# A change to a kernel

A Trainium2 kernel in raw Bass. Each change is traced through the code before it is run; then its result is given, and at the end why.

## The inputs

From the reference program:

~~~python
D_MODEL = 1024
BATCH = 1
SEQ = 256
DEPTH = 2
HEAD_DIM = 64
POOL_WINDOWS = (2, 4, 8, 16)
POOL_GROUPS = 4
POOL_GROUP_DIM = 64
POOL_WIDTH = POOL_GROUPS * POOL_GROUP_DIM
DIFF_HEADS = 4
DIFF_V_DIM = 2 * HEAD_DIM
DIFF_QK_WIDTH = DIFF_HEADS * 2 * HEAD_DIM
DIFF_WIDTH = DIFF_HEADS * DIFF_V_DIM
SB_HEADS = 4
SB_WIDTH = SB_HEADS * HEAD_DIM
FOX_HEADS = 4
FOX_WIDTH = FOX_HEADS * HEAD_DIM
N_BRANCHES = 4
BRANCH_WIDTHS = (POOL_WIDTH, DIFF_WIDTH, SB_WIDTH, FOX_WIDTH)
MIX_WIDTH = POOL_WIDTH + DIFF_WIDTH + SB_WIDTH + FOX_WIDTH
IN_SPLITS = (POOL_WIDTH,
             DIFF_QK_WIDTH, DIFF_QK_WIDTH, DIFF_WIDTH,
             SB_WIDTH, SB_WIDTH, SB_WIDTH,
             FOX_WIDTH, FOX_WIDTH, FOX_WIDTH, FOX_HEADS,
             N_BRANCHES * D_MODEL)
D_IN = sum(IN_SPLITS)
D_FF = -(-(8 * D_MODEL) // (3 * 256)) * 256
Q_BLOCK = 128
ROPE_THETA = 10000.0
NORM_EPS = 1e-6
kernel_name = 'hybrid_gated_parallel_mixers'
_drawn_inputs = setup_inputs
def setup_inputs(seed: int = 0) -> dict:
    key = jax.random.key(seed)
    ks = jax.random.split(key, 22)
    branch_row_scale = jnp.concatenate(
        [jnp.full((w,), w ** -0.5, jnp.float32) for w in BRANCH_WIDTHS])[:, None]
    return {
        'x': _normal(ks[0], (BATCH, SEQ, D_MODEL), 1.0),
        'attn_norm': 1.0 + _normal(ks[1], (DEPTH, D_MODEL), 0.02),
        'ffn_norm': 1.0 + _normal(ks[2], (DEPTH, D_MODEL), 0.02),
        'w_in': _normal(ks[3], (DEPTH, D_MODEL, D_IN), D_MODEL ** -0.5),
        'b_gate': _normal(ks[4], (DEPTH, N_BRANCHES, D_MODEL), 0.1),
        'b_forget': 3.0 + _normal(ks[5], (DEPTH, FOX_HEADS), 0.5),
        'pool_w': _normal(ks[6], (DEPTH, POOL_GROUPS, POOL_GROUP_DIM, POOL_GROUP_DIM), POOL_GROUP_DIM ** -0.5),
        'pool_scale': 1.0 + _normal(ks[7], (DEPTH, POOL_WIDTH), 0.02),
        'diff_q_norm': 1.0 + _normal(ks[8], (DEPTH, HEAD_DIM), 0.02),
        'diff_k_norm': 1.0 + _normal(ks[9], (DEPTH, HEAD_DIM), 0.02),
        'diff_subln': 1.0 + _normal(ks[10], (DEPTH, DIFF_V_DIM), 0.02),
        'lam_q1': _normal(ks[11], (DEPTH, HEAD_DIM), 0.1),
        'lam_k1': _normal(ks[12], (DEPTH, HEAD_DIM), 0.1),
        'lam_q2': _normal(ks[13], (DEPTH, HEAD_DIM), 0.1),
        'lam_k2': _normal(ks[14], (DEPTH, HEAD_DIM), 0.1),
        'fox_q_norm': 1.0 + _normal(ks[15], (DEPTH, HEAD_DIM), 0.02),
        'fox_k_norm': 1.0 + _normal(ks[16], (DEPTH, HEAD_DIM), 0.02),
        'w_branch': _normal(ks[17], (DEPTH, MIX_WIDTH, D_MODEL), 1.0) * branch_row_scale,
        'w_out': _normal(ks[18], (DEPTH, D_MODEL, D_MODEL), D_MODEL ** -0.5),
        'w_ffn_up': _normal(ks[19], (DEPTH, D_MODEL, 2 * D_FF), D_MODEL ** -0.5),
        'w_ffn_down': _normal(ks[20], (DEPTH, D_FF, D_MODEL), D_FF ** -0.5),
    }
def setup_inputs(seed=0):
    import zlib
    import numpy as np
    out = dict(_drawn_inputs(seed))
    spreads = {}
    factors = {'ffn_norm': 3.148,
     'pool_scale': 4.962,
     'diff_q_norm': 5.343,
     'diff_k_norm': 5.142,
     'diff_subln': 5.259,
     'lam_q1': 2.732,
     'lam_q2': 2.81,
     'lam_k2': 2.675,
     'fox_q_norm': 8.0,
     'fox_k_norm': 8.0}
    for name, (base, spread) in spreads.items():
        noise = np.random.default_rng([zlib.crc32(name.encode()), seed]).standard_normal(out[name].shape)
        drawn = base * np.exp(spread * noise) if base else spread * noise
        out[name] = __import__('jax').numpy.asarray(drawn.astype(out[name].dtype))
    for name, factor in factors.items():
        out[name] = (out[name] * factor).astype(out[name].dtype)
    return out
~~~

## The kernel

This version passes the check below. Parts that the changes do not touch are left out, as marked.

~~~python
import math
from contextlib import ExitStack
import numpy as np
import concourse.bass as bass
from concourse import mybir
F32 = mybir.dt.float32
F32R = mybir.dt.float32r
BF16 = mybir.dt.bfloat16
I32 = mybir.dt.int32
ALU = mybir.AluOpType
ACT = mybir.ActivationFunctionType
AX_X = mybir.AxisListType.X
P = 128
TT = 2
SEQ = TT * P
DEPTH = 2
D = 1024
KD = D // P
HD = 64
NC = 512
# ... lines 21 to 70 left out
U = len(UNITS)
# ... lines 72 to 88 left out
def timetable(*entries):
    table = {}
    for slot, stage, *args in entries:
# ... lines 92 to 102 stand in the diff
BIAS_AT = [G0 + 1 + 4 * g for g in range(8)]
PE_MID = {0: [("tr_norm", "attn", 1, 0), ("tr_norm", "attn", 1, 1)],
# ... lines 105 to 108 left out
def stage_parts(stage, *args):
    if stage == "tr_norm":
        which, t, b = args
        return [((stage, which, t, b), "ABTO"[2 * t + b])]
    if stage == "tr_qk":
        return [((stage, args[0], t), QK_BANKS[args[0]][t]) for t in range(TT)]
    if stage == "tr_ss":
# ... lines 116 to 122 stand in the diff
    if stage == "scores":
        kind, h = args
        return [((stage, kind, h), "AB")]
# ... lines 126 to 130 left out
STAGE_EVENTS = [e for e, _ in stage_parts(*PE_NEXT)]
# ... lines 132 to 134 left out
QUAD = 32
NQUAD = P // QUAD
FF_BLOCKS = [4] * NPAIR + [2]
FF_DONE = [FIRST[("ffu", _p)] + 4 for _p in range(NPAIR)] + [LAST["fflast"] + 1]
FF_TURN = [_u + 1 for _u in FF_DONE[:-1]] + [FF_DONE[-1] + 4]
TURN_AT = {"dq": 16, "fox": 33, "diff": 48}
# ... lines 141 to 147 stand in the diff
        SPREAD_AT.setdefault(_u, []).append((_s, _way))
for _s, _at in PROBS_AT.items():
    for _u, _way in zip(_at, ("probs_out", "probs_back")):
        SPREAD_AT.setdefault(_u, []).append((_s, _way))
for _p, _u in enumerate(FF_TURN):
    for _a in range(NQUAD):
# ... lines 154 to 175 stand in the diff
    (41, "maxima", "fox", 0), (41, "pv_evac", "diff", 2), (41, "softmax", "fox", 0), (41, "probs_turn", "fox", 0),
    (44, "gate", 3), (45, "pv_evac", "diff", 3), (46, "diff_norm"), (46, "turn", "diff"), (47, "maxima", "fox", 1),
    (48, "softmax", "fox", 1), (48, "probs_turn", "fox", 1), (49, "gate", 4), (49, "pool_evac_b"), (52, "gate", 5),
# ... lines 179 to 222 left out
def constant_blocks():
    q = np.arange(P)
    key, col = q[:, None], q[None, :]
    blocks = {}
    blocks["ident"] = np.eye(P)
# ... lines 228 to 234 stand in the diff
    ang = np.arange(SEQ, dtype=np.float32)[:, None] * inv[None, :]
    cos, sin = np.cos(ang), np.sin(ang)
    cc = np.concatenate([cos, cos], 1).reshape(TT, P, HD)
    ss = np.concatenate([-sin, sin], 1).reshape(TT, P, HD)
# ... lines 239 to 241 left out
    blocks["lam"] = np.tile(np.array(lam), (P, 1))
    blocks["one_minus_lam"] = np.tile(1.0 - np.array(lam), (P, 1))
# ... lines 244 to 250 left out
def build(nc, x, attn_norm, ffn_norm, w_in, b_gate, w_branch, w_out, w_ffn_up, w_ffn_down, consts, params, turned_x, out):
# ... lines 252 to 258 left out
    with ExitStack() as ctx:
        def sb(name, shape, dt=F32, stack=ctx, align=32):
            return stack.enter_context(nc.sbuf_tensor(name, shape, dt, align_bytes=align))
        event_order, more_in_first = {}, {}
        first_norm = {("norm", "attn", t, b): 4 * (b + 1) for t in range(TT) for b in range(2)}
        def signal(name, events, more=0):
            events = list(events)
            semaphore = ctx.enter_context(nc.semaphore(name))
            event_order[id(semaphore)] = {e: i + 1 for i, e in enumerate(events)}
            more_in_first[id(semaphore)] = more
            assert len(event_order[id(semaphore)]) == len(events)
            return semaphore
        def nth(semaphore, layer, event):
            order_in_layer = event_order[id(semaphore)]
            if layer == 0 and event in first_norm:
                return first_norm[event]
            return layer * len(order_in_layer) + order_in_layer[event] + more_in_first[id(semaphore)]
        def sem(name):
            return ctx.enter_context(nc.semaphore(name))
# ... lines 278 to 281 left out
        hT = [sb("hT_hi", [P, KD, SEQ], F32R, align=LINE), sb("hT_lo", [P, KD, SEQ], F32R, align=LINE)]
# ... lines 283 to 289 stand in the diff
        lamv = parameters[:, 4 * HD:8 * HD].rearrange("p (n d) -> p n d", n=4)
# ... lines 291 to 306 left out
        mixing = ExitStack()
        oT = [sb("oT_hi", [P, 10, SEQ], F32R, mixing, LINE), sb("oT_lo", [P, 10, SEQ], F32R, mixing, LINE)]
        queries = [sb(f"queries_{part}", [P, 4, SEQ], F32R, mixing, LINE) for part in ("hi", "lo")]
# ... lines 310 to 318 stand in the diff
        o_d = sb("o_d", [P, TT, 4, P], F32, mixing)
        v_s = sb("v_s", [P, TT, 256], F32, mixing)
# ... lines 321 to 325 left out
        forgetsT = {"fq": queries[0][:, 2, :], "fk": keys[0][:, 2, :]}
        sb1 = sb("sb1", [P, 2, 384], F32, mixing)
        sb2 = sb("sb2", [P, 2, 384], F32, mixing)
# ... lines 329 to 334 stand in the diff
        ffn_area = ExitStack()
        aT = [sb("aT_hi", [P, KF, SEQ], F32R, ffn_area, LINE), sb("aT_lo", [P, KF, SEQ], F32R, ffn_area, LINE)]
        ffn_area.close()
        def scratch(t, n, width=512):
            return wide[:, t, 2048 + n * 512:2048 + n * 512 + width]
        XN, TA, TB, SQ = range(4)
# ... lines 341 to 347 stand in the diff
        def hn(t):
            return wide[:, t, 0:D]
        gain_row = {"ffn": wide[:, 0, D:2 * D], "attn": wide[:, 1, D:2 * D]}
# ... lines 351 to 358 left out
        normed_place = (quads(wide[:, 0, 0:D]), quads(wide[:, 1, 0:D]))
        unused = (quads(o_d[:, :, :, :].rearrange("p t h d -> p (t h d)")), quads(probs_room[:, 0:D]))
        def turning(stage):
# ... lines 362 to 370 stand in the diff
        def spread_columns(stage, t, blocks):
            return turning(stage)[1][:, :, t, blocks[0]:blocks[1], :].rearrange("p g k q -> p k g q")
        def by_quads(part, blocks, t):
# ... lines 374 to 378 left out
        def c(name):
            a, w = ccol[name]
            return con[:, a:a + w]
        bulk = ctx.enter_context(nc.psum_tensor("bulk", [P, 2, TT, NC], F32))
        bankAB = ctx.enter_context(nc.psum_tensor("bankAB", [P, 2, NC], F32))
        bankT = ctx.enter_context(nc.psum_tensor("bankT", [P, NC], F32))
        bankO = ctx.enter_context(nc.psum_tensor("bankO", [P, NC], F32))
        bank = {"A": bankAB[:, 0, :], "B": bankAB[:, 1, :], "T": bankT[:, :], "O": bankO[:, :]}
# ... lines 387 to 394 left out
        stage_done = signal("stage_done", STAGE_EVENTS, -2 * TT)
        lhs_hi = signal("lhs_hi", evac_events(ACT_ORDER), KD - 2 - 2 * TT)
        lhs_lo = signal("lhs_lo", evac_events(DVE_ORDER), KD - 2 * TT)
# ... lines 398 to 409 left out
        act_step, vec_step, pool_step = sem("act_step"), sem("vec_step"), sem("pool_step")
# ... lines 411 to 414 left out
        u_ready = signal("u_ready", range(TT))
        forget_in = signal("forget_in", range(TT))
# ... lines 417 to 419 left out
        turned = [(w, t) for w in ("dq", "dk") for t in range(TT)] + ["fq", "fk"]
        qkT_ready = signal("qkT_ready", turned)
        forgetsT_ready = signal("forgetsT_ready", ["both"])
        qkT_hi = signal("qkT_hi", turned)
# ... lines 424 to 433 stand in the diff
        maxed = signal("maxed", jobs)
        exped = signal("exped", jobs)
        probs_ready = signal("probs_ready", jobs)
# ... lines 437 to 457 left out
        block_turned = signal("block_turned", turned_stages)
# ... lines 459 to 470 stand in the diff
            else:
                engine.wait_ge(block_spread, 16 * NQUAD * NQUAD * nth(block_spread, layer, stage))
        def wait_probs(engine, layer, job):
            engine.wait_ge(probs_back, 16 * NQUAD * nth(probs_back, layer, job))
        def rows_to_dram(engine, layer, stage):
            if layer:
                wait_spread(engine, layer - 1, stage)
            engine.wait_ge(block_turned, nth(block_turned, layer, stage))
            engine.dma_start(dram_rows[stage].rearrange("a r b x -> (a r) b x"),
                             turning(stage)[0].rearrange("p b t k q -> p b (t k q)")).then_inc(rows_out, 16)
        def rows_from_dram(engine, layer, stage):
            engine.wait_ge(rows_out, 16 * nth(rows_out, layer, stage))
# ... lines 483 to 485 left out
        def probs_to_dram(engine, layer, job):
            if layer:
                wait_probs(engine, layer - 1, job)
            engine.wait_ge(probs_turned, nth(probs_turned, layer, job))
            engine.dma_start(dram_probs[job].rearrange("a r b x -> (a r) b x"),
                             probs_turning[job].rearrange("p (b x) -> p b x", b=NQUAD)).then_inc(probs_out, 16)
# ... lines 492 to 497 stand in the diff
            for b in range(NQUAD):
                engine.dma_start(probs_spread[job][b * QUAD:(b + 1) * QUAD, :].rearrange("p (a x) -> p a x", a=NQUAD),
                                 dram_probs[job][:, :, b, :].rearrange("a r x -> r a x")).then_inc(probs_back, 16)
        def wait_item(engine, layer, name, t):
            if t == 0 and name in EARLY:
                engine.wait_ge(early_done, nth(early_done, layer, name))
            else:
                engine.wait_ge(unit_done, nth(unit_done, layer, LAST[name]))
# ... lines 506 to 515 left out
        def _(sp):
            filled = [0] * RAW
            def load_unit(g):
# ... lines 519 to 523 left out
                rows = weights[matrix][layer, k * P:(k + 2) * P, :].rearrange("(k p) n -> p k n", p=P)
# ... lines 525 to 539 left out
            tiles = w_in[0, 2 * P:4 * P, OFF["dq"]:OFF["dq"] + NC].rearrange("(k p) n -> k p n", p=P)
# ... lines 541 to 610 left out
            def count_step():
                steps[0] += 1
                return steps[0]
# ... lines 614 to 676 left out
        def _(act):
            steps = [0]
            def count_step():
                steps[0] += 1
                return steps[0]
# ... lines 682 to 735 left out
            def qk_evac(layer, which):
# ... lines 737 to 745 left out
            def pool_evac_a(layer):
                act.wait_ge(stage_done, nth(stage_done, layer, ("pool_a",)))
                act.activation(pooledT, bank["T"].rearrange("p (n q) -> p n q", n=2), ACT.Copy).then_inc(pooled, 1)
            def pool_evac_b(layer):
# ... lines 750 to 752 left out
            def ss(layer):
                act.wait_ge(y_ready["attn"], nth(y_ready["attn"], layer, "y"))
                for t in range(TT):
                    wait_item(act, layer, "ss", t)
                    src = item_bank(layer, ITEM_AT["ss"], t)
                    act.activation(scratch(t, SQ), src, ACT.Copy, scale=y_attn[:, t:t + 1]).then_inc(ss_staged, 1)
            def ss_evac(layer):
                for t in range(TT):
                    act.wait_ge(stage_done, nth(stage_done, layer, ("tr_ss", t)))
                    src = bank["TO"[t]].rearrange("p (k q) -> p k q", k=4)
# ... lines 763 to 768 stand in the diff
                        .then_inc(v_ready, 1)
            def pf(layer):
                for t in range(TT):
# ... lines 772 to 790 stand in the diff
            def svfq(layer):
                act.wait_ge(normed, nth(normed, layer, ("dk", 1)))
                fox_staged(layer, "fq", "svfq", 256, v_s)
            def fkfv(layer):
                fox_staged(layer, "fk", "fkfv", 0, v_f)
            def fox_evac(layer, which):
                wait_spread(act, layer, "fox")
                at = 2 * ("fq", "fk").index(which)
                for t in range(TT):
                    last = act.activation(by_quads(qT[which][0], (0, 2), t), spread_columns("fox", t, (at, at + 2)), ACT.Copy)
                last.then_inc(qkT_hi, 1)
            def forget_evac(layer):
# ... lines 803 to 805 left out
            def softmax(layer, kind, h):
# ... lines 807 to 809 left out
                for b, m in (("A", 0), ("B", 1)):
                    act.activation(expd[:, m, P:P + SEQ], bank[b][:, P:P + SEQ], ACT.Exp, bias=nmx[:, m:m + 1],
                                   accum_out=den[:, m:m + 1])
                    last = act.activation(expd[:, m, 0:P], bank[b][:, 0:P], ACT.Exp, bias=nmx[:, 2 + m:3 + m],
                                          accum_out=den[:, 2 + m:3 + m])
                last.then_inc(exped, 1)
            def probs_evac(layer, kind, h):
# ... lines 817 to 826 left out
            def diff_evac(layer, t):
                wait_spread(act, layer, "diff")
                lhs_part(layer, ("diff", t), by_quads(oT[0], (2, 6), t), spread_columns("diff", t, (0, 4)), gsub)
            def sigmoid(layer, n, t):
# ... lines 831 to 833 left out
            def merged_evac(layer, j):
# ... lines 835 to 838 left out
            def ff_gate(layer, p):
# ... lines 840 to 842 left out
                for t in range(TT):
# ... lines 844 to 846 left out
                    act.activation(ff_tmp(t, p, width), item_bank(layer, ITEM_AT[item], t)[:, 0:width],
                                   ACT.Sigmoid, scale=y_ffn[:, t:t + 1]).then_inc(ff_sig, 1)
            def act_evac(layer, p):
                wait_spread(act, layer, ("act", p))
                for t in range(TT):
                    lhs_part(layer, ("act", p, t), by_quads(aT[0], act_blocks(p), t), spread_columns(("act", p), t, (0, FF_BLOCKS[p])))
# ... lines 853 to 866 stand in the diff
            act.dma_start(raw[:, 0, 0, :], w_in[0, 0:P, OFF["dq"]:OFF["dq"] + NC]).then_inc(first_tile_loaded[0], 16)
            act.dma_start(raw[:, 0, 1, :], w_in[0, P:2 * P, OFF["dq"]:OFF["dq"] + NC]).then_inc(raw_loaded[0], 16)
            act.preload_act_table_set("natural_log_exp_and_others")
            for u in range(2):
# ... lines 871 to 874 left out
                act.activation(w_hi[:, u, 0, :], raw[:, u, 0, :], ACT.Copy).then_inc(first_tile_ready, 1)
                loaded[u] += 16
                act.wait_ge(raw_loaded[u], loaded[u])
                act.activation(w_hi[:, u, 1, :], raw[:, u, 1, :], ACT.Copy).then_inc(hi_ready, 1)
# ... lines 879 to 900 left out
        def _(vec):
            steps = [0]
            def count_step():
                steps[0] += 1
                return steps[0]
# ... lines 906 to 1016 left out
            def fox_forget(layer):
# ... lines 1018 to 1027 left out
            def cum_evac(layer):
                vec.wait_ge(stage_done, nth(stage_done, layer, ("cum",)))
# ... lines 1030 to 1032 left out
                vec.wait_ge(vec_step, count_step())
                vec.tensor_tensor(low.bitcast(F32R), cumulated, high, ALU.subtract).then_inc(vec_step, 1)
                vec.wait_ge(vec_step, count_step())
                vec.tensor_scalar(forgets["fk"][:, :, :, 2:4], forgets["fq"][:, :, :, 0:2], -1.0, None, ALU.mult) \
                    .then_inc(forget_out, 1)
            def pool_evac_b(layer):
                vec.wait_ge(lhs_hi, nth(lhs_hi, layer, ("pool", 1)))
# ... lines 1040 to 1053 stand in the diff
                    high, low = (by_quads(part, (0, 4), t) for part in qT[which])
                    if which in TURN_AT:
# ... lines 1056 to 1058 left out
                    vec.tensor_tensor(low, src, high.bitcast(F32), ALU.subtract).then_inc(qkT_ready, 1)
            def fox_evac(layer, which):
                vec.wait_ge(qkT_hi, nth(qkT_hi, layer, which))
                at = 2 * ("fq", "fk").index(which)
                for t in range(TT):
                    high, low = (by_quads(part, (0, 2), t) for part in qT[which])
                    last = vec.tensor_tensor(low, spread_columns("fox", t, (at, at + 2)), high.bitcast(F32), ALU.subtract)
                last.then_inc(qkT_ready, 1)
            def ss_evac(layer):
# ... lines 1068 to 1075 left out
            def sb_evac(layer, pair):
                lhs_rest(layer, ("sb", pair), oT[1][:, 6 + pair, :], bank["O"][:, 0:SEQ], oT[0][:, 6 + pair, :])
            def maxima(layer, kind, h):
# ... lines 1079 to 1105 left out
                        vec.tensor_scalar(probs_of["fox"][i][:, P:P + SEQ], expd[:, i, P:P + SEQ], r[:, i:i + 1], None, ALU.mult)
                        last = vec.tensor_scalar(probs_of["fox"][i][:, 0:P], expd[:, i, 0:P],
                                                 r[:, 2 + i:3 + i], None, ALU.mult)
# ... lines 1109 to 1112 left out
                    vec.tensor_copy(o_d[:, :, h, :], bank["O"][:, 0:SEQ].rearrange("p (t d) -> p t d", t=TT)) \
# ... lines 1114 to 1148 left out
                    vec.scalar_tensor_tensor(out=wide[:, t, g * NC:(g + 1) * NC], in0=item_bank(layer, ITEM_AT[("gate", g)], t),
                                             scalar=y_attn[:, t:t + 1], in1=bias[:, g % 2, :], op0=ALU.mult,
                                             op1=ALU.add).then_inc(gate_ready, 1)
# ... lines 1152 to 1177 left out
            def turn_blocks(layer, stage, ready, event, source):
                vec.wait_ge(ready, nth(ready, layer, event))
                turned, _, blocks = turning(stage)
                for t in range(TT):
                    last = vec.transpose(turned[:, :, t, 0:blocks, :].rearrange("p g k q -> p k g q"),
                                         source(t).rearrange("p (k g q) -> p k g q", g=NQUAD, q=QUAD))
                last.then_inc(block_turned, 1)
            def turn(layer, stage):
# ... lines 1186 to 1191 left out
            def probs_turn(layer, kind, h):
# ... lines 1193 to 1195 left out
                elif layer:
                    vec.wait_ge(probs_out, 16 * nth(probs_out, layer - 1, jobs[-1]))
                n = len(probs_of[kind])
                turned = probs_turning[kind, h].rearrange("p (g i k q) -> p i k g q", g=NQUAD, i=n, k=3)
                for i in range(n):
                    last = vec.transpose(turned[:, i, :, :, :], probs_of[kind][i].rearrange("p (k g q) -> p k g q", g=NQUAD, q=QUAD))
                last.then_inc(probs_turned, 1)
            def act_turn(layer, p):
                turn_blocks(layer, ("act", p), ff_ready, (p, 1), lambda t: ff_act(t, p, FF_BLOCKS[p] * P))
            def act_evac(layer, p):
                for t in range(TT):
                    lhs_rest(layer, ("act", p, t), by_quads(aT[1], act_blocks(p), t),
                             spread_columns(("act", p), t, (0, FF_BLOCKS[p])), by_quads(aT[0], act_blocks(p), t))
# ... lines 1209 to 1222 stand in the diff
                    vec.wait_ge(first_tile_hi, k + 1)
                else:
                    vec.wait_ge(lhs_hi, k - 1)
                vec.scalar_tensor_tensor(out=hT[1][:, k, :], in0=first_x[:, k, :], scalar=first_gain[:, k:k + 1],
                                         in1=hT[0][:, k, :].bitcast(F32), op0=ALU.mult, op1=ALU.subtract).then_inc(lhs_lo, 1)
# ... lines 1228 to 1236 left out
            for g in range(DEPTH * U):
                layer, u = divmod(g, U)
                if g == FIRST["dk"]:
# ... lines 1240 to 1248 stand in the diff
                        continue
# ... lines 1250 to 1258 left out
            vec.tensor_tensor(xs, item_bank(DEPTH - 1, ITEM_AT[("down", 1)], 1), xs, ALU.add).then_inc(vec_step, 1)
            vec.wait_ge(vec_step, count_step())
# ... lines 1261 to 1265 left out
        def _(pe):
            identity = c("ident")
            last_read = {b: None for b in "ABTO"}
            def take(banks, *freed):
                for b in banks:
                    if last_read[b] is not None:
                        sig, layer, event = last_read[b]
                        pe.wait_ge(sig, nth(sig, layer, event))
                    last_read[b] = freed
# ... lines 1275 to 1278 left out
            def product_pair(halves, start, stop):
                for a_part, b_part in ((0, 0), (0, 1), (1, 0)):
                    for dst, a, b in halves:
                        ins = pe.matmul(dst, a[a_part], b[b_part], start=start and a_part + b_part == 0,
                                        stop=stop and a_part == 1, skip_group_check=True)
                return ins
# ... lines 1285 to 1314 left out
            def cum(layer):
                pe.wait_ge(forget_out, nth(forget_out, layer, "softplus"))
                take("T", forget_out, layer, "aug")
                sp = fg[:, 4, :]
# ... lines 1319 to 1321 left out
            def pool_a(layer):
# ... lines 1323 to 1332 left out
                ins.then_inc(stage_done, 1)
            def pool_b(layer):
                pe.wait_ge(pooled, nth(pooled, layer, "pooled"))
                take("T", lhs_lo, layer, ("pool", 1))
                for pr in range(2):
                    ins = pe.matmul(bank["T"][:, pr * SEQ:(pr + 1) * SEQ], poolw[:, pr, :], pooledT[:, pr, :],
                                    start=(pr == 0), stop=True, skip_group_check=True)
                ins.then_inc(stage_done, 1)
            def sb_scores(layer, pair):
# ... lines 1342 to 1377 stand in the diff
                pe.wait_ge(masks_ready, 1)
                q, k = ("dq", "dk") if kind == "diff" else ("fq", "fk")
# ... lines 1380 to 1384 left out
                rows = [slice(i * HD, (i + 1) * HD) for i in range(2)]
# ... lines 1386 to 1397 left out
                for i in range(2):
                    b = bank["AB"[i]]
                    diagonal = b.rearrange("p (k q) -> p k q", k=4)[:, 0:3:2, :]
# ... lines 1401 to 1403 left out
            def pv(layer, kind, h):
# ... lines 1405 to 1413 left out
                else:
                    wait_probs(pe, layer, (kind, h))
                    blocks = probs_blocks((kind, h))
# ... lines 1417 to 1421 left out
                    for i, (o, v) in enumerate(halves):
                        ins = pe.matmul(o[:, P:SEQ], v_f[:, 1, v], blocks[:, i, 2, :, :], start=False, stop=True,
                                        skip_group_check=True)
                ins.then_inc(stage_done, 1)
            def tr_merged(layer, j):
                for t in range(TT):
                    pe.wait_ge(merged_ready, nth(merged_ready, layer, (j, t)))
                    name = ("AB", "TO")[j][t]
                    take(name, lhs_lo, layer, ("merged", j, t))
                    for k in range(4):
# ... lines 1432 to 1438 stand in the diff
                if kind == "branch":
                    event = (("pool", k) if k < 2 else ("diff", t) if k < 6 else ("sb", k - 6) if k < 8 else ("fox", k - 8))
# ... lines 1441 to 1609 left out
~~~

## The check

Each version is built for the chip and then run in the instruction-level simulator with its race detector on. The run must end, and the outputs must be finite and agree with the reference within bounds. A version can fail by a data race, a semaphore race, a deadlock, NaN or inf, wrong values, a read of memory that it has not written, or a refusal by the build. The simulator fills memory that was never written with NaN and refuses most reads of bytes that still belong to an earlier tile.

## Change 1, to the kernel above

~~~diff
--- before.py
+++ after.py
@@ -92,11 +92,11 @@
         table.setdefault(slot, []).append((stage, *args))
     return table
 MIXING_PE = [
-    (9, "tr_ss"), (14, "sb_scores", 0), (18, "sb_sums", 0), (20, "sb_out", 0), (20, "sb_scores", 1), (23, "sb_sums", 1),
-    (24, "tr_qk", "dk"), (25, "sb_out", 1), (25, "scores", "diff", 0), (30, "scores", "diff", 1), (35, "cum"),
-    (35, "scores", "diff", 2), (35, "pv", "diff", 0), (37, "scores", "diff", 3), (37, "tr_forget"), (42, "pv", "diff", 1),
-    (42, "scores", "fox", 0), (42, "pv", "diff", 2), (45, "pv", "diff", 3), (45, "pool_a"), (47, "scores", "fox", 1),
-    (47, "pool_b"), (56, "pv", "fox", 0), (56, "pv", "fox", 1), (68, "tr_merged", 0), (73, "tr_merged", 1)]
+    (9, "tr_ss"), (14, "sb_scores", 0), (20, "sb_scores", 1), (24, "tr_qk", "dk"), (25, "sb_out", 0),
+    (25, "scores", "diff", 0), (30, "sb_out", 1), (30, "scores", "diff", 1), (35, "cum"), (35, "scores", "diff", 2),
+    (35, "pv", "diff", 0), (37, "scores", "diff", 3), (37, "tr_forget"), (42, "pv", "diff", 1), (42, "scores", "fox", 0),
+    (42, "pv", "diff", 2), (45, "pv", "diff", 3), (45, "pool_a"), (47, "scores", "fox", 1), (47, "pool_b"),
+    (56, "pv", "fox", 0), (56, "pv", "fox", 1), (68, "tr_merged", 0), (73, "tr_merged", 1)]
 _PE = [(0, "tr_norm", "attn", 0, 1)] + MIXING_PE + [(F0, "tr_norm", "ffn", 0, 1)]
 _PE.sort(key=lambda e: e[0])
 PE_TIMETABLE = timetable(*_PE)
@@ -116,7 +116,7 @@
         return [((stage, t), "TO"[t]) for t in range(TT)]
     if stage in ("cum", "pool_a", "pool_b", "tr_forget"):
         return [((stage,), "T")]
-    if stage in ("sb_scores", "sb_sums"):
+    if stage == "sb_scores":
         return [((stage, args[0]), "AB")]
     if stage == "sb_out":
         return [((stage, args[0]), "O")]
@@ -141,7 +141,8 @@
 SPREAD_AT = {}
 ROWS_AT = {"dq": (20, 20), "fox": (36, 37), "diff": (50, 51)}
 BY_DRAM = tuple(ROWS_AT)
-PROBS_AT = {("diff", 0): (31, 32), ("diff", 1): (35, 36), ("diff", 2): (40, 41), ("diff", 3): (42, 43), ("fox", 0): (45, 47),
+STICKS = [("sb", pair) for pair in range(2)]
+PROBS_AT = {("sb", 0): (23, 24), ("sb", 1): (26, 27), ("diff", 0): (31, 32), ("diff", 1): (35, 36), ("diff", 2): (40, 41), ("diff", 3): (42, 43), ("fox", 0): (45, 47),
             ("fox", 1): (51, 52)}
 for _s, _at in ROWS_AT.items():
     for _u, _way in zip(_at, ("out", "back")):
@@ -154,22 +155,22 @@
         SPREAD_AT.setdefault(_u + AHEAD + _a, []).append((("act", _p), _a))
 EARLY = [name for g, size in GROUPS.items() for name, last in LAST.items() if g <= last < g + size]
 MIXING_ACT = [
-    (4, "qk_norm", "dq"), (8, "ss"), (10, "ss_evac"), (11, "lambda_sums"), (14, "qk_norm", "dk"), (14, "sb_logs", 0),
-    (14, "sb_split", 0), (16, "sb_weights", 0), (19, "svfq"), (20, "sb_logs", 1), (21, "sb_split", 1), (21, "sb_evac", 0),
-    (21, "fkfv"), (22, "sb_weights", 1), (23, "qk_evac", "dq"), (24, "qk_evac", "dk"), (25, "sb_evac", 1), (25, "dv"),
-    (27, "softmax", "diff", 0), (30, "pf"), (30, "fox_forget"), (32, "softmax", "diff", 1), (34, "probs_evac", "diff", 0),
-    (36, "softmax", "diff", 2), (37, "forget_evac"), (38, "softmax", "diff", 3), (39, "fox_evac", "fq"),
-    (39, "fox_evac", "fk"), (41, "probs_evac", "diff", 1), (42, "probs_evac", "diff", 2), (42, "softmax", "fox", 0),
-    (44, "probs_evac", "diff", 3), (46, "pool_evac_a"), (46, "sigmoid", 0, 0), (48, "softmax", "fox", 1),
-    (48, "sigmoid", 0, 1), (48, "sigmoid", 1, 0), (48, "sigmoid", 1, 1), (49, "pool_evac_b"), (53, "sigmoid", 2, 1),
-    (53, "sigmoid", 2, 0), (55, "diff_evac", 1), (55, "diff_evac", 0), (56, "pv_evac", "fox", 0), (56, "pv_evac", "fox", 1),
-    (60, "sigmoid", 3, 0), (61, "sigmoid", 3, 1), (69, "merged_evac", 0), (72, "merged_evac", 1)]
+    (4, "qk_norm", "dq"), (8, "ss"), (10, "ss_evac"), (11, "lambda_sums"), (14, "qk_norm", "dk"), (14, "sb_breaks", 0),
+    (19, "svfq"), (20, "sb_breaks", 1), (21, "fkfv"), (23, "qk_evac", "dq"), (24, "qk_evac", "dk"), (25, "dv"),
+    (26, "sb_evac", 0), (27, "softmax", "diff", 0), (30, "pf"), (30, "fox_forget"), (31, "sb_evac", 1),
+    (32, "softmax", "diff", 1), (34, "probs_evac", "diff", 0), (36, "softmax", "diff", 2), (37, "forget_evac"),
+    (38, "softmax", "diff", 3), (39, "fox_evac", "fq"), (39, "fox_evac", "fk"), (41, "probs_evac", "diff", 1),
+    (42, "probs_evac", "diff", 2), (42, "softmax", "fox", 0), (44, "probs_evac", "diff", 3), (46, "pool_evac_a"),
+    (46, "sigmoid", 0, 0), (48, "softmax", "fox", 1), (48, "sigmoid", 0, 1), (48, "sigmoid", 1, 0), (48, "sigmoid", 1, 1),
+    (49, "pool_evac_b"), (53, "sigmoid", 2, 1), (53, "sigmoid", 2, 0), (55, "diff_evac", 1), (55, "diff_evac", 0),
+    (56, "pv_evac", "fox", 0), (56, "pv_evac", "fox", 1), (60, "sigmoid", 3, 0), (61, "sigmoid", 3, 1), (69, "merged_evac", 0),
+    (72, "merged_evac", 1)]
 MIXING_DVE = [
     (3, "qk_sums", "dq"), (5, "row_mean"), (5, "qk_norm", "dq"), (7, "lambda_sums"), (7, "ss_evac"), (10, "lambdas"),
-    (14, "qk_norm", "dk"), (14, "sb_mask", 0), (14, "sb_split", 0), (16, "turn", "dq"), (19, "sb_mask", 1),
-    (20, "sb_split", 1), (22, "sb_evac", 0), (23, "qk_evac", "dq"), (24, "qk_evac", "dk"), (25, "sb_evac", 1),
-    (25, "maxima", "diff", 0), (27, "softmax", "diff", 0), (27, "probs_turn", "diff", 0), (29, "pf"), (29, "fox_norm"),
-    (29, "fox_forget"), (30, "maxima", "diff", 1), (32, "softmax", "diff", 1), (32, "probs_turn", "diff", 1), (32, "gate", 0),
+    (14, "qk_norm", "dk"), (16, "turn", "dq"), (19, "sb_weights", 0), (19, "sb_turn", 0), (22, "sb_weights", 1),
+    (22, "sb_turn", 1), (23, "qk_evac", "dq"), (24, "qk_evac", "dk"), (25, "maxima", "diff", 0), (26, "sb_evac", 0),
+    (27, "softmax", "diff", 0), (27, "probs_turn", "diff", 0), (29, "pf"), (29, "fox_norm"), (29, "fox_forget"),
+    (30, "maxima", "diff", 1), (31, "sb_evac", 1), (32, "softmax", "diff", 1), (32, "probs_turn", "diff", 1), (32, "gate", 0),
     (32, "cum_evac"), (33, "maxima", "diff", 2), (33, "turn", "fox"), (36, "pv_evac", "diff", 0), (36, "gate", 1),
     (37, "softmax", "diff", 2), (37, "probs_turn", "diff", 2), (37, "maxima", "diff", 3), (39, "softmax", "diff", 3),
     (39, "probs_turn", "diff", 3), (39, "fox_evac", "fq"), (39, "fox_evac", "fk"), (40, "gate", 2), (41, "pv_evac", "diff", 1),
@@ -228,7 +229,6 @@
     blocks["causal"] = np.where(col > key, NEG, 0.0)
     blocks["strict_neg"] = np.where(key >= col, NEG, 0.0)
     blocks["minus_upto"] = (key <= col) * -1.0
-    blocks["minus_from"] = (key >= col) * -1.0
     blocks["minus_ones"] = -np.ones((P, P))
     half = HD // 2
     inv = np.float32(10000.0) ** (-np.arange(half, dtype=np.float32) / np.float32(half))
@@ -283,7 +283,6 @@
         wide = sb("wide", [P, TT, 4 * D])
         con = sb("con", [P, ncol])
         masks = sb("masks", [P, 3, P], BF16)
-        sums = sb("sums", [P, 2, P], F32R)
         bias = sb("bias", [P, 2, NC])
         parameters = sb("parameters", [P, NPARAM])
         gains = parameters[:, 0:4 * HD].rearrange("p (n d) -> p n d", n=4)
@@ -310,9 +309,6 @@
         keys = [sb(f"keys_{part}", [P, 4, SEQ], F32R, mixing) for part in ("hi", "lo")]
         qT = {"dq": queries, "dk": keys, "fq": queries, "fk": keys}
         sT = keys
-        sticks = ExitStack()
-        softplus = [sb(f"softplus_{part}", [P, 2, 384], F32R, sticks) for part in ("hi", "lo")]
-        sticks.close()
         v_d = sb("v_d", [P, TT, 512], F32, mixing)
         fox_gained = sb("fox_gained", [P, TT, 512], F32, mixing)
         foxes = {"fq": fox_gained[:, :, 0:256], "fk": fox_gained[:, :, 256:512]}
@@ -329,6 +325,7 @@
         expd = sb2
         probs_room = sb("probs_room", [P, 1152], F32, mixing)
         probs_diff = probs_room[:, 0:384]
+        stays, breaks = sb1, sb2
         probs_of = {"diff": [probs_diff[:, :]], "fox": [sb1[:, 0, :], sb1[:, 1, :]]}
         probsT = probs_room[:, 384:1152].rearrange("p (i q) -> p i q", i=2)
         mixing.close()
@@ -341,7 +338,7 @@
         def xn(which, t):
             at, width = {"dq": (2048, 512), "dk": (0, 512), "fq": (512, 256), "fk": (768, 256), "fox": (512, 512)}[which]
             return wide[:, t, at:at + width]
-        pool_u = [v_s[:, t, :] for t in range(TT)]
+        pool_u = [wide[:, 1, 3072 + 256 * t:3072 + 256 * (t + 1)] for t in range(TT)]
         pooledT = foxes["fq"][:, :, :]
         first_gain = wide[:, 0, 0:KD]
         first_x = wide[:, 0, KD:KD + KD * SEQ].rearrange("p (k q) -> p k q", k=KD)
@@ -362,9 +359,13 @@
             kind = stage if isinstance(stage, str) else stage[0]
             blocks = FF_BLOCKS[stage[1]] if kind == "act" else 4
             return (*{"act": normed_place, "dq": unused, "diff": late, "merged": late}.get(kind, early), blocks)
-        probs_turning = {**{("diff", h): wide[:, 0, 3072 + 384 * (h % 2):3456 + 384 * (h % 2)] for h in range(4)},
+        flat = {"v_d": v_d[:, :, :].rearrange("p t d -> p (t d)"), "o_d": o_d[:, :, :, :].rearrange("p t h d -> p (t h d)"),
+                "fox_gained": fox_gained[:, :, :].rearrange("p t d -> p (t d)")}
+        probs_turning = {("sb", 0): flat["v_d"][:, 0:768], ("sb", 1): flat["o_d"][:, 0:768],
+                         **{("diff", h): wide[:, 0, 3072 + 384 * (h % 2):3456 + 384 * (h % 2)] for h in range(4)},
                          **{("fox", p): wide[:, 0, 3072:3840] for p in range(2)}}
-        probs_spread = {**{("diff", h): wide[:, h % 2, 2048:2432] for h in range(4)},
+        probs_spread = {("sb", 0): flat["fox_gained"][:, 0:768], ("sb", 1): probs_room[:, 384:1152],
+                        **{("diff", h): wide[:, h % 2, 2048:2432] for h in range(4)},
                         ("fox", 0): wide[:, 1, 3072:3840], ("fox", 1): probs_room[:, 384:1152]}
         def probs_blocks(job):
             return probs_spread[job].rearrange("p (g i k q) -> p i k g q", g=NQUAD, i=1 if job[0] == "diff" else 2, k=3)
@@ -424,10 +425,7 @@
         sT_hi = signal("sT_hi", range(TT))
         ss_staged = signal("ss_staged", range(TT))
         sT_ready = signal("sT_ready", range(TT))
-        sb_ln = signal("sb_ln", range(2))
-        sb_sp = signal("sb_sp", range(2))
-        sb_hi = signal("sb_hi", range(2))
-        sb_lo = signal("sb_lo", range(2))
+        sb_broken = signal("sb_broken", range(2))
         sb_w = signal("sb_w", range(2))
         v_ready = signal("v_ready", [(v, t) for v in ("sv", "fv", "dv") for t in range(TT)])
         jobs = JOBS
@@ -459,12 +457,12 @@
         block_spread = signal("block_spread", spread_stages)
         rows_out = signal("rows_out", BY_DRAM)
         rows_back = signal("rows_back", BY_DRAM)
-        probs_turned = signal("probs_turned", jobs)
-        probs_out = signal("probs_out", jobs)
-        probs_back = signal("probs_back", jobs)
+        probs_turned = signal("probs_turned", STICKS + jobs)
+        probs_out = signal("probs_out", STICKS + jobs)
+        probs_back = signal("probs_back", STICKS + jobs)
         dram_rows = {stage: nc.dram_tensor(f"rows_{stage}", (NQUAD, QUAD, NQUAD, 2 * D // 8), F32, kind="Internal").ap() for stage in BY_DRAM}
         dram_probs = {(kind, h): nc.dram_tensor(f"probs_{kind}{h}", (NQUAD, QUAD, NQUAD, (1 if kind == "diff" else 2) * 96), F32, kind="Internal").ap()
-                      for kind, h in jobs}
+                      for kind, h in STICKS + jobs}
         def wait_spread(engine, layer, stage):
             if stage in BY_DRAM:
                 engine.wait_ge(rows_back, 16 * NQUAD * nth(rows_back, layer, stage))
@@ -492,6 +490,8 @@
         def probs_from_dram(engine, layer, job):
             if job in (("diff", 2), ("diff", 3)):
                 engine.wait_ge(probsT_ready, nth(probsT_ready, layer, job[1] - 2))
+            if job == ("fox", 0):
+                engine.wait_ge(stage_done, nth(stage_done, layer, ("pool_a",)))
             if job == ("fox", 1):
                 engine.wait_ge(stage_done, nth(stage_done, layer, ("pv", "diff", 3)))
             engine.wait_ge(probs_out, 16 * nth(probs_out, layer, job))
@@ -763,6 +763,7 @@
                     act.activation(sT[0][:, 0:2, t * P:(t + 1) * P], src[:, 0:2, :], ACT.Copy, scale=HD ** -0.5)
                     act.activation(sT[0][:, 2:4, t * P:(t + 1) * P], src[:, 2:4, :], ACT.Copy).then_inc(sT_hi, 1)
             def dv(layer):
+                act.wait_ge(probs_out, 16 * nth(probs_out, layer, ("sb", 0)))
                 for t in range(TT):
                     wait_item(act, layer, "dv", t)
                     act.activation(v_d[:, t, :], item_bank(layer, ITEM_AT["dv"], t), ACT.Copy, scale=y_attn[:, t:t + 1]) \
@@ -772,19 +773,12 @@
                     act.wait_ge(forget_in, nth(forget_in, layer, t))
                     act.activation(pool_u[t], item_bank(layer, ITEM_AT["pf"], t)[:, 0:256], ACT.Copy,
                                    scale=y_attn[:, t:t + 1]).then_inc(u_ready, 1)
-            def sb_logs(layer, pair):
+            def sb_breaks(layer, pair):
                 act.wait_ge(stage_done, nth(stage_done, layer, ("sb_scores", pair)))
-                act.activation(sb1[:, :, :], bankAB[:, :, 0:384], ACT.Abs).then_inc(act_step, 1)
-                act.wait_ge(act_step, count_step())
-                act.activation(sb2[:, :, :], sb1[:, :, :], ACT.Exp, scale=-1.0).then_inc(act_step, 1)
-                act.wait_ge(act_step, count_step())
-                act.activation(sb1[:, :, :], sb2[:, :, :], ACT.Ln, bias=1.0).then_inc(sb_ln, 1)
-            def sb_split(layer, pair):
-                act.wait_ge(sb_sp, nth(sb_sp, layer, pair))
-                act.activation(softplus[0][:, :, :], sb2[:, :, :], ACT.Copy).then_inc(sb_hi, 1)
-            def sb_weights(layer, pair):
-                act.wait_ge(stage_done, nth(stage_done, layer, ("sb_sums", pair)))
-                act.activation(sb1[:, :, :], bankAB[:, :, 0:384], ACT.Exp).then_inc(sb_w, 1)
+                if pair:
+                    act.wait_ge(probs_turned, nth(probs_turned, layer, ("sb", pair - 1)))
+                act.activation(stays[:, :, :], bankAB[:, :, 0:384], ACT.Sigmoid, scale=-1.0)
+                act.activation(breaks[:, :, :], bankAB[:, :, 0:384], ACT.Sigmoid).then_inc(sb_broken, 1)
             def sb_evac(layer, pair):
                 act.wait_ge(stage_done, nth(stage_done, layer, ("sb_out", pair)))
                 lhs_part(layer, ("sb", pair), oT[0][:, 6 + pair, :], bank["O"][:, 0:SEQ])
@@ -853,14 +847,14 @@
             def nothing(*_):
                 pass
             stages = dict(residual=nothing, gain=nothing, squares=row_squares, norm_ffn=nothing, norm_evac=norm_evac,
-                          qk_norm=qk_norm, lambda_sums=lambda_sums, lambdas=nothing, pf=pf, sb_split=sb_split, maxima=nothing,
-                          sb_mask=nothing, fox_norm=nothing,
+                          qk_norm=qk_norm, lambda_sums=lambda_sums, lambdas=nothing, pf=pf, maxima=nothing,
+                          fox_norm=nothing,
                           fox_forget=fox_forget, qk_evac=qk_evac, cum_evac=nothing, pool_evac_a=pool_evac_a,
-                          pool_evac_b=pool_evac_b, ss=ss, ss_evac=ss_evac, sb_logs=sb_logs, svfq=svfq,
-                          sb_weights=sb_weights, sb_evac=sb_evac, forget_evac=forget_evac, fox_evac=fox_evac, fkfv=fkfv, dv=dv,
+                          pool_evac_b=pool_evac_b, ss=ss, ss_evac=ss_evac, svfq=svfq,
+                          sb_evac=sb_evac, forget_evac=forget_evac, fox_evac=fox_evac, fkfv=fkfv, dv=dv,
                           softmax=softmax, probs_evac=probs_evac, pv_evac=pv_evac, diff_norm=nothing,
                           diff_evac=diff_evac, gate=nothing, sigmoid=sigmoid, branch=nothing,
-                          merged_evac=merged_evac, ff_gate=ff_gate, ff_up=nothing, turn=nothing, probs_turn=nothing, act_turn=nothing, act_evac=act_evac)
+                          merged_evac=merged_evac, ff_gate=ff_gate, ff_up=nothing, sb_breaks=sb_breaks, sb_weights=nothing, sb_turn=nothing, turn=nothing, probs_turn=nothing, act_turn=nothing, act_evac=act_evac)
             def first_hi(k):
                 act.wait_ge(turned_x_loaded[k // 2], 16)
                 act.activation(hT[0][:, k, :], first_x[:, k, :], ACT.Copy, scale=first_gain[:, k:k + 1]).then_inc(lhs_hi, 1)
@@ -1040,14 +1034,22 @@
                 for pr in range(2):
                     lhs_rest(layer, ("pool", pr), oT[1][:, pr, :], bank["T"][:, pr * SEQ:(pr + 1) * SEQ], oT[0][:, pr, :],
                              psc[:, pr:pr + 1])
-            def sb_mask(layer, pair):
-                vec.wait_ge(sb_ln, nth(sb_ln, layer, pair))
-                vec.scalar_tensor_tensor(out=sb2[:, :, :], in0=bankAB[:, :, 0:384], scalar=0.0, in1=sb1[:, :, :],
-                                         op0=ALU.max, op1=ALU.add).then_inc(sb_sp, 1)
-            def sb_split(layer, pair):
-                vec.wait_ge(sb_hi, nth(sb_hi, layer, pair))
-                vec.tensor_tensor(softplus[1][:, :, :], sb2[:, :, :], softplus[0][:, :, :].bitcast(F32), ALU.subtract) \
-                    .then_inc(sb_lo, 1)
+            def sb_weights(layer, pair):
+                vec.wait_ge(sb_broken, nth(sb_broken, layer, pair))
+                for i in range(2):
+                    for part in (stays[:, i, 383:P:-1], stays[:, i, P - 1:0:-1]):
+                        last = vec.tensor_tensor_scan(part, part, part, 1.0, op0=ALU.mult, op1=ALU.min)
+                last.then_inc(vec_step, 1)
+                vec.wait_ge(vec_step, count_step())
+                vec.tensor_tensor(breaks[:, :, 0:383], breaks[:, :, 0:383], stays[:, :, 1:384], ALU.mult).then_inc(sb_w, 1)
+            def sb_turn(layer, pair):
+                vec.wait_ge(sb_w, nth(sb_w, layer, pair))
+                if pair:
+                    vec.wait_ge(rows_out, 16 * nth(rows_out, layer, "dq"))
+                turned = probs_turning["sb", pair].rearrange("p (g i k q) -> p i k g q", g=NQUAD, i=2, k=3)
+                for i in range(2):
+                    last = vec.transpose(turned[:, i, :, :, :], breaks[:, i, :].rearrange("p (k g q) -> p k g q", g=NQUAD, q=QUAD))
+                last.then_inc(probs_turned, 1)
             def qk_evac(layer, which):
                 for t in range(TT):
                     vec.wait_ge(qkT_hi, nth(qkT_hi, layer, (which, t)))
@@ -1209,14 +1211,14 @@
             def nothing(*_):
                 pass
             stages = dict(qk_sums=qk_sums, row_mean=row_mean, residual=residual, gain=gain, squares=nothing, norm_ffn=norm_ffn, norm_evac=norm_evac,
-                          qk_norm=qk_norm, lambda_sums=lambda_sums, lambdas=lambdas, pf=pf_items, sb_split=sb_split, maxima=maxima,
+                          qk_norm=qk_norm, lambda_sums=lambda_sums, lambdas=lambdas, pf=pf_items, maxima=maxima,
                           fox_forget=fox_forget, qk_evac=qk_evac, cum_evac=cum_evac, pool_evac_a=nothing,
-                          pool_evac_b=pool_evac_b, ss=nothing, ss_evac=ss_evac, sb_logs=nothing, svfq=nothing,
-                          sb_mask=sb_mask, fox_norm=fox_norm,
-                          sb_weights=nothing, sb_evac=sb_evac, forget_evac=nothing, fox_evac=fox_evac, fkfv=nothing, dv=nothing,
+                          pool_evac_b=pool_evac_b, ss=nothing, ss_evac=ss_evac, svfq=nothing,
+                          fox_norm=fox_norm,
+                          sb_evac=sb_evac, forget_evac=nothing, fox_evac=fox_evac, fkfv=nothing, dv=nothing,
                           softmax=softmax, probs_evac=nothing, pv_evac=pv_evac, diff_norm=diff_norm,
                           diff_evac=diff_evac, gate=gate, sigmoid=nothing, branch=branch,
-                          merged_evac=merged_evac, ff_gate=ff_gate, ff_up=ff_up, turn=turn, probs_turn=probs_turn, act_turn=act_turn, act_evac=act_evac)
+                          merged_evac=merged_evac, ff_gate=ff_gate, ff_up=ff_up, sb_breaks=nothing, sb_weights=sb_weights, sb_turn=sb_turn, turn=turn, probs_turn=probs_turn, act_turn=act_turn, act_evac=act_evac)
             vec.memset(warm[:, :], 0.0).then_inc(warm_ready, 1)
             def first_lo(k):
                 if k < 2:
@@ -1240,9 +1242,7 @@
                     vec.wait_ge(consts_loaded, 16)
                 if g == MASKS_AT:
                     for i, name in enumerate(("ident", "causal", "strict_neg")):
-                        vec.tensor_copy(masks[:, i, :], c(name))
-                    for i, name in enumerate(("minus_from", "minus_ones")):
-                        last = vec.tensor_copy(sums[:, i, :], c(name))
+                        last = vec.tensor_copy(masks[:, i, :], c(name))
                     last.then_inc(masks_ready, 1)
                 for stage, *args in DVE_TIMETABLE.get(u, ()):
                     if g < 2 and stage in ("norm_evac", "gain") or (stage, *args) == NORM_AHEAD:
@@ -1342,36 +1342,27 @@
                 pe.wait_ge(masks_ready, 1)
                 for t in range(TT):
                     pe.wait_ge(sT_ready, nth(sT_ready, layer, t))
-                take("AB", sb_w, layer, pair)
+                take("AB", sb_broken, layer, pair)
                 rows = [slice(i * HD, (i + 1) * HD) for i in range(2)]
-                product_pair([(bank["AB"[i]][:, 0:SEQ], [part[r, 2 + pair, 0:P] for part in sT],
-                               [part[r, pair, :] for part in sT]) for i, r in enumerate(rows)], True, False)
-                product_pair([(bank["AB"[i]][:, SEQ:SEQ + P], [part[r, 2 + pair, P:SEQ] for part in sT],
-                                     [part[r, pair, P:SEQ] for part in sT]) for i, r in enumerate(rows)], False, False)
+                product_pair([(bank["AB"[i]][:, P:P + SEQ], [part[r, pair, P:SEQ] for part in sT],
+                               [part[r, 2 + pair, :] for part in sT]) for i, r in enumerate(rows)], True, False)
+                product_pair([(bank["AB"[i]][:, 0:P], [part[r, pair, 0:P] for part in sT],
+                               [part[r, 2 + pair, 0:P] for part in sT]) for i, r in enumerate(rows)], False, False)
                 for i in range(2):
                     diagonal = bank["AB"[i]].rearrange("p (k q) -> p k q", k=4)[:, 0:3:2, :]
-                    ins = pe.matmul(diagonal, masks[:, 0, :], masks[:, 2:3, :].broadcast_to([P, 2, P]),
+                    ins = pe.matmul(diagonal, masks[:, 2, :], masks[:, 0:1, :].broadcast_to([P, 2, P]),
                                     start=False, stop=True, skip_group_check=True)
                 ins.then_inc(stage_done, 1)
-            def sb_sums(layer, pair):
-                pe.wait_ge(sb_lo, nth(sb_lo, layer, pair))
-                for i in range(2):
-                    b = bank["AB"[i]]
-                    for part in softplus:
-                        sp = part[:, i, :]
-                        pe.matmul(b[:, 0:SEQ + P], sums[:, 0, :], sp[:, :], start=False, stop=False, skip_group_check=True)
-                        ins = pe.matmul(b[:, P:SEQ], sums[:, 1, :], sp[:, SEQ:SEQ + P], start=False, stop=part is softplus[1],
-                                        skip_group_check=True)
-                ins.then_inc(stage_done, 1)
             def sb_out(layer, pair):
-                pe.wait_ge(sb_w, nth(sb_w, layer, pair))
+                wait_probs(pe, layer, ("sb", pair))
+                blocks = probs_blocks(("sb", pair))
                 pe.wait_ge(v_ready, nth(v_ready, layer, ("sv", 1)))
                 take("O", lhs_lo, layer, ("sb", pair))
                 for i in range(2):
                     r, h = i * HD, 2 * pair + i
-                    pe.matmul(bank["O"][r:r + HD, 0:SEQ], v_s[:, 0, h * HD:(h + 1) * HD], sb1[:, i, 0:SEQ],
+                    pe.matmul(bank["O"][r:r + HD, 0:SEQ], v_s[:, 0, h * HD:(h + 1) * HD], blocks[:, i, 0:2, :, :],
                               start=True, stop=False, skip_group_check=True)
-                    ins = pe.matmul(bank["O"][r:r + HD, P:SEQ], v_s[:, 1, h * HD:(h + 1) * HD], sb1[:, i, SEQ:SEQ + P],
+                    ins = pe.matmul(bank["O"][r:r + HD, P:SEQ], v_s[:, 1, h * HD:(h + 1) * HD], blocks[:, i, 2, :, :],
                                     start=False, stop=True, skip_group_check=True)
                 ins.then_inc(stage_done, 1)
             def scores(layer, kind, h):
@@ -1432,7 +1423,7 @@
                         ins = pe.transpose(bank[name][:, k * P:(k + 1) * P], merged(t)[:, (4 * j + k) * P:(4 * j + k + 1) * P], identity)
                     ins.then_inc(stage_done, 1)
             stages = dict(tr_norm=tr_norm, tr_qk=tr_qk, tr_forget=tr_forget, tr_ss=tr_ss, cum=cum, pool_a=pool_a, pool_b=pool_b,
-                          sb_scores=sb_scores, sb_sums=sb_sums, sb_out=sb_out, scores=scores, pv=pv,
+                          sb_scores=sb_scores, sb_out=sb_out, scores=scores, pv=pv,
                           tr_merged=tr_merged)
             def lhs_of(name, k, t):
                 kind = name if isinstance(name, str) else name[0]
~~~

### Trace

1. The diff, in order.
- `MIXING_PE`: `sb_sums` goes; `sb_out` moves from slots 20/25 to 25/30. `stage_parts` drops `sb_sums` (banks A, B).
- `STICKS` and `PROBS_AT`: SP moves sb 0 at indices 23/24 and sb 1 at 26/27.
- `MIXING_ACT`, `MIXING_DVE`: `sb_breaks` on ACT; `sb_weights` and `sb_turn` on DVE; `sb_evac` at 26/31.
- `minus_from`, `sums` and `softplus` removed; `stays, breaks = sb1, sb2`.
- `pool_u` moves from `v_s` to `wide[:, 1, 3072:3584]`.
- Turning rooms: `v_d`, `o_d`. Spread rooms: `fox_gained`, `probs_room[:, 384:1152]`.
- Semaphores: `sb_broken` replaces four; the three probs semaphores and `dram_probs` gain `STICKS`.
- New waits in `probs_from_dram` (fox 0, `pool_a`) and in `dv` (`probs_out`).
- `sb_scores` transposed; `sb_out` reads `probs_blocks`; stage tables renamed.

2. `sb_scores`. The stationary operand is now part `pair` (queries, scaled in `ss_evac`), the moving one `2 + pair` (keys). Columns 128:384 hold query block 1 against keys 0..255, and 0:128 hold query block 0 against keys 0..127. The first product starts the bank. The second has `start=False` on untouched columns; their bits were cleared across the bank, so it overwrites, as the Trainium skill says of `first_mm`. For the mask, `masks[:, 2, :]` against the identity gives strict[k, q], NEG where key >= query, on chunks 0 and 2. Those are the two diagonals. Correct.

3. The weights. Is the suffix product right? `stays[:, i, 383:P:-1]` visits 383..129 and `P - 1:0:-1` visits 127..1, starting from 1.0. The state becomes (stay * state) min stay. With state <= 1 the min changes nothing. Then `breaks[k] *= stays[k+1]`. Column 127 takes unscanned `stays[128]`, but key 127 in query block 0 is always masked, so its break is 0. Column 383 stays unmultiplied and is masked too. All 384 columns are written. The inputs start at one partition, so no quadrant trouble arises.

4. DVE order. The scans update disjoint slices. The last increments `vec_step`, followed by `vec.wait_ge(vec_step, count_step())`: one increment, one count. `sb_turn` waits on `sb_w`. ACT overwrites `stays` and `breaks` for pair 1 only after `probs_turned` for sb 0, behind both reads. Next, `softmax` writes `expd` (sb2). Its wait lines are left out; DVE `maxima` follows `sb_turn` 1 in the strict FIFO.

5. PSUM. `take("AB", sb_broken, ...)` makes the next A/B writer wait for the second sigmoid, which follows the first in ACT's FIFO. Bank O: `sb_out` 1 at slot 30 waits on `lhs_lo` of sb 0, made by DVE at slot 26. `sb_evac` 0 on ACT at 26 needs only `sb_out` 0. No cycle.

6. Layout. 4 * 2 * 3 * 32 = 768 columns, and the DRAM inner size is 2 * 96 = 192. `probs_blocks` uses i=2 for sb, as for fox. Chunks 0:2 multiply `v_s` block 0 into columns 0:256; chunk 2 multiplies block 1 into 128:256. Values agree with the attention.

7. Room `v_d`. `sb_turn` 0 writes 0:768 and the DMA reads them. `dv` writes after `act.wait_ge(probs_out, ...)`, so it cannot overtake. In layer 1, `sb_turn` follows `sb_broken`, hence `sb_scores`, which PE issues after the earlier `pv` reads. Closed.

8. Room `o_d`. Dq blocks sit there from slot 16; `sb_turn` 1 waits on `rows_out` for dq. The next writer is `pv_evac` at 36, behind PE's `pv`, which follows `sb_out` 1, which waited for `probs_back`, issued after `probs_out` of sb 1. The chain holds.

9. Room `fox_gained[0:768]`. The DMA lands around SP index 24 and PE reads at slot 25. DVE's `sb_evac` 0 at 26 stands before `fox_norm` at 29, so a later gain write is behind the read. The body of `fox_staged` is left out.

10. Room `probs_room[:, 384:1152]`. The dq spread occupies columns 0:1024 and `qk_evac dq` reads it on ACT and DVE at slot 23. SP's sb 1 return waits on `probs_out`, from `sb_turn` 1 at slot 22, one stage earlier. Can the DMA overwrite columns 384:1024 before those reads? No wait in `probs_from_dram` names `qkT_hi` or `qkT_ready`. What remains is SP's own order: index 27 comes among weight loads that reuse raw slots freed by ACT and DVE. `RAW`, `AHEAD` and the load's waits are left out. The preamble converts four units, so unit j is probably converted at iteration j-4. Whether the load at index 27 needs iteration 23 finished is not shown. This remains the open risk, not a proved race.

11. After that room: `probs_evac` for diff 0 at ACT slot 34 rewrites `probsT`. ACT's `sb_evac` 1 at 31 waited for `sb_out` 1. Ordered.

12. `pool_u`. ACT writes at slot 30, PE `pool_a` reads at 45, and the fox 0 DMA into `wide[:, 1, 3072:3840]` now waits on `pool_a`. Gates 0 to 5 end at column 3072. `v_s` stays intact until `sb_out` 1. The bodies of `fox_norm` and the `early` rooms are left out. Diff turning already uses `wide[:, 0, 3072:]` from slot 27, so scratch there looks retired.

13. Semaphore counts. The order sb 0, sb 1, diff 0... matches SP indices 23 to 52. On `probs_out` SP waits for each count before the next out: 16, 32, 48. `probs_back` gains 64 per job without SP waiting between jobs. Could sb 1's increments meet sb 0's wait? The diff jobs have the same form: diff 1 returns at index 36 while ACT's diff 0 wait stands at 34. The sticks bring no new pattern, but that comparison does not itself prove order.

14. Deadlock. SP 23 needs DVE 19, then ACT 14 and PE 14. SP 26 needs DVE 22, `rows_out` from SP 20 and PE 20. PE blocks at 25 on SP 24. All point backwards.

15. Weighing. Arithmetic, layout, counts and most rooms close on printed lines. The riskiest new access is sb 1's return into `probs_room` over the dq spread; only SP's unseen load waits, with the back placed at index 27, could close it. No printed line proves the failure, so a pass is expected, with a data race the main alternative.

Verdict before the run: it passes the check (chance of passing: 62 in 100).

### Result

The version passed the check. It also gave the right result on a Trainium2 chip.

## Why change 1 passed

A near version failed with a data race:

~~~text
RaceCondition: Single-core race (core 0)
WRITE(v_s) without proper synchronization with prior op READ(v_s) which is PE instruction #471, but this WRITE is only synchronized with PE instructions through #458.
Prior Instruction I-5064 :  PE Matmult wait:S[lhs_lo]>=9 out=[dt.float32@bankO_set:[[512, 64], [1, 256]]] in=[dt.float32@probs_room_set+384:[[1152, 128], [32, 2], [192, 4], [1, 32]], dt.float32@v_s_set+128:[[512, 128], [1, 64]]] start_tensor_calc=True stop_tensor_calc=False tile_size=(128, 64) tile_position=(0, 0) 
[cut]
~~~

From that version to this one:

~~~diff
--- before.py
+++ after.py
@@ -339,5 +339,5 @@
             at, width = {"dq": (2048, 512), "dk": (0, 512), "fq": (512, 256), "fk": (768, 256), "fox": (512, 512)}[which]
             return wide[:, t, at:at + width]
-        pool_u = [v_s[:, t, :] for t in range(TT)]
+        pool_u = [wide[:, 1, 3072 + 256 * t:3072 + 256 * (t + 1)] for t in range(TT)]
         pooledT = foxes["fq"][:, :, :]
         first_gain = wide[:, 0, 0:KD]
@@ -491,4 +491,6 @@
             if job in (("diff", 2), ("diff", 3)):
                 engine.wait_ge(probsT_ready, nth(probsT_ready, layer, job[1] - 2))
+            if job == ("fox", 0):
+                engine.wait_ge(stage_done, nth(stage_done, layer, ("pool_a",)))
             if job == ("fox", 1):
                 engine.wait_ge(stage_done, nth(stage_done, layer, ("pv", "diff", 3)))
~~~

The easy break is `v_s`. The change moves `sb_out` 1 on PE from slot 25 to 30 and ACT's `sb_evac` 1 from 25 to 31, behind `pf` at 30.

In the kernel before the change, `pool_u` also lay in `v_s`. There ACT's `sb_evac` 1 at 25 ran `act.wait_ge(stage_done, nth(stage_done, layer, ("sb_out", pair)))` before `pf` wrote. After the move that wait comes too late.

The near version kept `pool_u = [v_s[:, t, :] for t in range(TT)]`. The message's read is I-5064, from `v_s` at +128 and `probs_room` at +384. That is pair 1, head 2, the first matmul of `sb_out` 1. The printed part does not name the write. The version that passes takes only `pool_u` out of `v_s`, and `pf` writes `pool_u`, so the write is `pf`'s copy.

Here `pool_u` is `wide[:, 1, 3072 + 256 * t:...]`, so `pf` leaves `v_s` alone. The next `v_s` writer, `svfq` in layer 1, stands behind layer 0's `sb_evac` 1 on ACT. The new place overlaps the fox 0 spread, `wide[:, 1, 3072:3840]`. The added `stage_done` wait on `pool_a` keeps that DMA behind PE's reads.

The rule comes from the message: a write must be synchronized with the prior read.

The trace in hindsight. Step 12 decided it: `pool_u` leaves `v_s`, and fox 0 waits on `pool_a`. It did not say why the move was needed, namely that `sb_evac` 1 now stands behind `pf` on ACT. Step 15 ranked `probs_room` as riskiest; the near run broke at `v_s`.

Step 14 leaves out the new `pool_a` wait: SP index 47 needs PE slot 45, which also points backwards.

Steps 4, 9, 10 and 12 lean on left-out lines, and step 10 leaves the raw-slot count open and guesses when a unit is converted. Step 13 closed on likeness to the diff jobs. The pass settles these doubts for the simulated run, without showing which unseen line orders the return into `probs_room`. The right chip result is a separate run and names no line either.

To carry over. When a change delays a read and the wait that follows it, look on the engine that held that wait for writers of the same buffer that now run first; and if the writer gets a new place, check what else is later written there.
